# A change to a kernel

A Trainium2 kernel in Tile. Each change is traced through the code before it is run; then its result is given, and at the end why.

## The inputs

From the reference program:

~~~python
D_MODEL = 1024
BATCH = 1
SEQ = 512
DEPTH = 2
HEAD_DIM = 64
N_RET_HEADS = 6
N_ATTN_HEADS = 6
N_GMLP_GROUPS = 4
GMLP_GROUP_DIM = 64
RET_WIDTH = N_RET_HEADS * HEAD_DIM
ATTN_WIDTH = N_ATTN_HEADS * HEAD_DIM
GMLP_WIDTH = N_GMLP_GROUPS * GMLP_GROUP_DIM
MIX_WIDTH = RET_WIDTH + ATTN_WIDTH + GMLP_WIDTH
IN_PROJ_WIDTH = 4 * RET_WIDTH + 3 * ATTN_WIDTH + 2 * GMLP_WIDTH
RET_CHUNK = 128
GMLP_CHUNK = 128
DILATED_PATTERNS = ((128, 1), (512, 4), (2048, 16))
ROPE_THETA = 10000.0
FFN_HIDDEN = ((8 * D_MODEL + 3 * 256 - 1) // (3 * 256)) * 256
EPS = 1e-6
MEM_LEN = 256
N_EVEN = (DEPTH + 1) // 2
N_ODD = DEPTH // 2
A_HEADS = 4
A_WIDTH = D_MODEL // 2
HEAD_DIM_2 = A_WIDTH // A_HEADS
IDX_HEADS = 16
IDX_DIM = 64
TOPK_MAX = 256
Q_BLOCK = 128
ROPE_THETA_2 = 500000.0
POOL_WINDOWS = (2, 4, 8, 16)
B_WIDTH = D_MODEL - A_WIDTH
POOL_GROUP = B_WIDTH // len(POOL_WINDOWS)
AB_SIZES = (A_WIDTH, A_WIDTH, A_WIDTH, B_WIDTH, IDX_HEADS * IDX_DIM, IDX_HEADS, IDX_DIM)
def setup_inputs(seed=0):
    out = dict(first_inputs(seed))
    for name, value in second_inputs(seed + 1).items():
        if name != "x":
            out[name + "_2"] = value
    return out
def setup_inputs(seed=0):
    import zlib
    import numpy as np
    out = dict(_drawn_inputs(seed))
    spreads = {}
    factors = {'norm_cross_2': 8.0,
     'norm_mem_2': 8.0,
     'a_q_norm_2': 8.0,
     'a_k_norm_2': 8.0,
     'pool_scale_2': 3.923,
     'conv_b_in_2': 8.0,
     'conv_dw_b_2': 5.724,
     'conv_ln_g_2': 3.648,
     'conv_ln_b_2': 8.0,
     'cross_q_norm_2': 8.0,
     'cross_k_norm_2': 8.0}
    for name, (base, spread) in spreads.items():
        noise = np.random.default_rng([zlib.crc32(name.encode()), seed]).standard_normal(out[name].shape)
        drawn = base * np.exp(spread * noise) if base else spread * noise
        out[name] = __import__('jax').numpy.asarray(drawn.astype(out[name].dtype))
    for name, factor in factors.items():
        out[name] = (out[name] * factor).astype(out[name].dtype)
    return out
~~~

## The kernel

This version passes the check below. Parts that the changes do not touch are left out, as marked.

~~~python
# ... lines 1 to 5 stand in the diff
import concourse.bass as bass
import concourse.tile as tile
from concourse import mybir
from concourse._compat import with_exitstack
F32 = mybir.dt.float32
F32R = mybir.dt.float32r
I32 = mybir.dt.int32
AF = mybir.ActivationFunctionType
OP = mybir.AluOpType
AX = mybir.AxisListType
PSUM = bass.MemoryType.PSUM
P = 128
T = 512
NT = 4
D = 1024
KD = 8
DEPTH = 2
# ... lines 23 to 30 left out
TAPS = 31
LAG = 3
DX = (3.0, 6.0, 13.0, 16.0, 2.0)
DR = (3.7, 1.4)
DT = (3.5, 2.6, 3.5, 2.6)
ORD = (1, 0, 0)
LEAD = (8, 9, 8, 8, 8, 8)
LOAD = 1.5 / D
DO = (3.2, 6.4, 9.0, 11.0)
DC = (3.2, 6.4, 9.0, 13.0)
DF = (2.9, 5.6, 7.8, 9.8)
BURST = 100
TAIL_PUMP = 2
# ... lines 44 to 57 stand in the diff
AT_ROPE = (1.5, 8.5)
DS = (3.0, 0.3, 0.55, 96.0, 2.2)
MEM_AT = -8
# ... lines 61 to 73 stand in the diff
def _weight_tiles(a):
    def moving(w):
        for i in range(4):
            yield _rows(w, 2 * i, 2)
    def by_rows(w):
        for k in range(w.shape[0] // P):
            yield w[k * P:(k + 1) * P]
    def pairs(w0, w1):
        for n in range(w0.shape[1] // P):
            yield _rows(w0[:, n * P:(n + 1) * P], 0, KD)
            yield _rows(w1[:, n * P:(n + 1) * P], 0, KD)
    for l in range(DEPTH):
        for name, n in CHUNKS_1:
            yield from moving(a["w_in"][l][:, COLS_1[name]:COLS_1[name] + n])
        w = a["w_out"][l]
        yield from by_rows(np.concatenate([w[384:768], w[768:1024], w[0:384]]))
        yield from pairs(a["w_gate_up"][l][:, :NF * P], a["w_gate_up"][l][:, NF * P:])
        yield from by_rows(a["w_down"][l])
    for l in range(DEPTH):
        wk, wv = a["cross_wk_2"][l], a["cross_wv_2"][l]
        if l == 0:
            w = a["w_in_ab_2"][0]
            yield from moving(w[:, 2048:2432])
            yield from moving(w[:, 2432:2816])
            yield from moving(np.concatenate([w[:, 2816:3072], w[:, 3088:3152], w[:, 3072:3088]], axis=1))
            for g in range(4):
                yield _rows(w[:, 1536 + g * P:1536 + (g + 1) * P], 0, KD)
            for c in range(3):
                yield from moving(w[:, c * 512:(c + 1) * 512])
# ... lines 103 to 116 stand in the diff
            yield from moving(a["cross_wq_2"][l][:, c * 512:(c + 1) * 512])
        yield from by_rows(a["cross_wo_2"][l])
        yield from pairs(a["ffn_w_gate_2"][l], a["ffn_w_up_2"][l])
        yield from by_rows(a["ffn_w_down_2"][l])
def _constants():
    p = np.arange(P)[:, None]
    c = np.arange(T)[None, :]
    delta = p + 384 - c
    mult = (delta <= 128).astype(int) + (delta % 4 == 0) + (delta % 16 == 0)
    mult = np.where(delta >= 0, mult, 0)
    dmask = np.where(mult > 0, 8.0 * np.log(np.maximum(mult, 1)), NEG)
    cmask = np.where(delta >= 0, 0.0, NEG)
    gamma = 1.0 - 2.0 ** (-5.0 - np.arange(6))
    at = (P * np.arange(NT)[None, :, None] + p[:, :, None]).astype(np.float64)
# ... lines 131 to 134 left out
    def tables(rot):
        half = rot // 2
        inv = f(500000.0) ** (-np.arange(half, dtype=f) * f(2.0) / f(rot))
        ang = np.arange(T, dtype=f)[:, None] * inv[None, :]
        cos = np.cos(ang).reshape(NT, P, half).transpose(1, 0, 2)
        sin = np.sin(ang).reshape(NT, P, half).transpose(1, 0, 2)
# ... lines 141 to 144 left out
    out = {
        "ident": np.eye(P), "dmask": dmask, "cmask": cmask, "rgq": gamma ** at, "rgk": gamma ** -at / 8.0, "pair": pair, "tril": tril,
# ... lines 147 to 149 left out
    return {k: np.ascontiguousarray(v, dtype=np.float32) for k, v in out.items()}
class _Clock:
    def __init__(self):
        self.now = 0.0
        self.heap = []
        self.n = 0
    def at(self, us, fn):
        self.n += 1
        heapq.heappush(self.heap, (self.now + us, self.n, fn))
    def due(self):
        while self.heap and self.heap[0][0] <= self.now:
            heapq.heappop(self.heap)[2]()
    def run(self, steps):
        for us, fn in steps:
            self.due()
            fn()
            self.now += us
    def until(self, reached):
        while not reached():
            self.step()
    def step(self):
        t, _, fn = heapq.heappop(self.heap)
        self.now = max(self.now, t)
        fn()
    def drain(self):
        while self.heap:
            self.step()
class _Weights:
    def __init__(self, nc, raw, hl, src, widths, depth, slots, clock):
        self.clock, self.ready, self.arrival, self.lead = clock, 0.0, {}, LEAD[0]
        self.nc, self.raw, self.hl, self.src = nc, raw, hl, src
        self.widths = widths
        self.offs = np.concatenate([[0], np.cumsum([abs(w) for w in widths])]) * P
        self.depth, self.slots = depth, slots
        self.loaded = self.split = self.taken = self.released = 0
        self.r, self.t = {}, {}
        self.low = nc.vector
# ... lines 187 to 192 left out
            self.r[j] = self.raw.tile([P, D], F32, tag="raw", name="raw")
# ... lines 194 to 198 left out
    def pump(self, most=BURST, force=False):
# ... lines 200 to 218 left out
    def get(self):
        j = self.taken
        self.taken += 1
        while j not in self.t and self.widths[j] > 0:
            self.pump(1, True)
        w = self.widths[j]
        if w < 0:
            self.split += 1
            return self.r.pop(j)[:, :-w], None
        t = self.t.pop(j)
        return t[:, 0, :w], t[:, 1, :w]
# ... lines 230 to 232 left out
def tile_mixers(ctx: ExitStack, tc: tile.TileContext, a: dict, widths: list, out: bass.AP):
    nc = tc.nc
    V, S, G, PE = nc.vector, nc.scalar, nc.gpsimd, nc.tensor
    ctx.enter_context(tc.manual_schedule())
    def pool(name, **kw):
        return tc.tile_pool(name=name, bufs=1, reuse_waits="tile", **kw)
    base = ctx.enter_context(pool("base"))
    psum = ctx.enter_context(pool("psum", space=PSUM))
    def load(pl, name, src=None, shape=None, dtype=F32, tag=None):
# ... lines 242 to 250 left out
    xh = base.tile([P, KD, T], F32R, name="xh")
    xl = base.tile([P, KD, T], F32R, name="xl")
    ident = base.tile([P, P], F32, name="ident")
# ... lines 254 to 262 left out
        def tile(self, shape, dtype, tag, name):
            return base.tile(shape, dtype, tag=tag, name=name, bufs=self.bufs)
    X = _Clock()
    W = _Weights(nc, _Bufs(3), _Bufs(8), a["ws"], widths, 3, 8, X)
    def load_x(t):
        nc.sync.dma_start(x[:, t, :], a["x"][t * P:(t + 1) * P, :])
    def bank(i):
        return psum.tile([P, T], F32, tag=f"b{i}", name=f"b{i}")
# ... lines 271 to 275 left out
        return base.tile([P, n], F32, tag=f"sm{n}", name=name, bufs=8 if n <= 4 else 3)
    def mm3(o, lh, ll, rh, rl, first, last):
        PE.matmul(o, lh, rh, start=first, stop=False)
        PE.matmul(o, lh, rl, start=False, stop=False)
        PE.matmul(o, ll, rh, start=False, stop=last)
    def rsqrt(dst, src, eps):
        n = src.shape[-1]
        G.tensor_scalar(dst, src, float(eps), 0.0, op0=OP.add, op1=OP.add)
        G.tensor_tensor(dst, dst, nhalf[:, :n], op=OP.pow)
    def split_from(dh, dl, src, low=None):
# ... lines 286 to 308 left out
        V.scalar_tensor_tensor(xn, x[:, t, :], r, gains["next"], op0=OP.mult, op1=OP.mult)
# ... lines 310 to 313 left out
    def settle(t, bk, post, last, banks, delays):
# ... lines 315 to 325 left out
        def add():
            for h in range(2):
                hs = slice(h * T, (h + 1) * T)
                if post:
                    V.scalar_tensor_tensor(tmp[:, hs], bk[h], r, gains["post"][:, hs], op0=OP.mult, op1=OP.mult)
                else:
                    V.tensor_add(x[:, t, hs], x[:, t, hs], bk[h])
            if post:
                V.tensor_add(x[:, t, :], x[:, t, :], tmp)
            if last:
                nc.sync.dma_start(out[t * P:(t + 1) * P, :], x[:, t, :])
            else:
                later(1, sq)
# ... lines 339 to 344 left out
        def tr():
# ... lines 346 to 353 left out
    def g1(key, ts, n, banks, held, evac, fetch=True, free=True, src=None, pump=None):
        sh, sl = src or (xh, xl)
        st = {}
# ... lines 357 to 386 left out
    def g1_all(chunks, pend, evacs):
        held = {}
        key, n = chunks[0]
        steps = []
# ... lines 391 to 400 left out
    def out_product(sh, sl, post, before=None, last=False, held=None, delays=None, order=tuple(range(KD)), flip=0):
        W.lead = LEAD[5]
        held, st = dict(held or {}), {}
        steps = []
        def step(t, k):
            def go():
                if k == order[0]:
                    st[t] = [bank(2 * ((t + flip) % 2)), bank(2 * ((t + flip) % 2) + 1)]
                if k not in held:
                    held[k] = W.get()
                wh, wl = held[k]
                for h in range(2):
                    hs = slice(h * T, (h + 1) * T)
                    mm3(st[t][h], sh[:, k, cols(t)], sl[:, k, cols(t)], wh[:, hs], wl[:, hs], k == order[0], k == order[-1])
                if t == NT - 1:
                    W.done()
                if ORD[2]:
                    W.pump()
                if k == order[-1]:
                    settle(t, st[t], post, last, (4 + 2 * (t % 2), 5 + 2 * (t % 2)), delays or DO)
                W.pump()
            return (1.3, go)
        for t in range(NT):
            for k in order:
                steps.append((0, (lambda t=t, k=k: before(t, k))) if before else (0, lambda: None))
                steps.append(step(t, k))
        return steps, [turn_of(NT - 1)]
    def ffn(pend, post, nxt, last=False):
        W.lead = LEAD[1]
        steps, st = [], {}
        pl_cm = pool("ffn")
        pl = pl_cm.__enter__()
        if not post:
            pl.tile([P, 48], F32, name="line")
# ... lines 435 to 470 left out
        steps[8] = (steps[8][0], lambda f=steps[8][1]: (nxt(), f()))
# ... lines 472 to 479 left out
        acc = {}
# ... lines 481 to 524 left out
    def rope_tables():
# ... lines 526 to 532 left out
        G.tensor_scalar(n, n, 12582912.0, 0.0, op0=OP.add, op1=OP.add)
        G.tensor_scalar(n, n, -12582912.0, 0.0, op0=OP.add, op1=OP.add)
        c1 = 6.28125
# ... lines 536 to 547 left out
    def hybrid(l, pend):
        W.lead = LEAD[0]
        cm = pool("hybrid")
        pl = cm.__enter__()
# ... lines 552 to 559 left out
        late = {}
# ... lines 561 to 573 left out
        def rope(key):
            def one(t, b):
# ... lines 576 to 587 left out
                def tr():
# ... lines 589 to 706 left out
        def retain(pr):
            if pr == 0:
                late["ret"] = pl.tile([P, 3, NT, P], F32, tag="ak", name="yret")
# ... lines 710 to 742 left out
        def gates(ts, bs_):
            if ts[0] == 0:
                late["rg"] = pl.tile([P, NT, 384], F32, tag="aq", name="srg")
# ... lines 746 to 765 left out
        def turn(t):
# ... lines 767 to 777 left out
        steps = g1_all(CHUNKS_1, pend, evacs)
# ... lines 779 to 782 left out
        steps.insert(len(pend) + 16 + 40, (0, start_ret))
        X.run(steps)
        o_steps, pend = out_product(xh, xl, True)
        X.run(o_steps)
        cm.__exit__(None, None, None)
        return pend
    def next_gains(nxt, post):
        def go():
            gain("next", nxt, "g0")
# ... lines 792 to 795 left out
    def first(t):
        trs[t] = norm(t, (4 + 2 * (t % 2), 5 + 2 * (t % 2)))
    def second():
        trs[1]()
        W.pump(1, True)
        first(3)
    load_x(0)
    gain("next", a["g_mix_pre"][0], "g0")
    nc.sync.dma_start(ident, a["ident"])
# ... lines 805 to 812 left out
    first(0)
    W.pump(1, True)
    trs[0]()
    W.pump(1, True)
    first(1)
    W.pump(1, True)
    def tables():
        W.pump(1, True)
        first(2)
# ... lines 822 to 824 left out
    pend = [second, lambda: trs[2](), lambda: trs[3]()]
    for l in range(DEPTH):
        pend = hybrid(l, pend)
        nxt = a["g_mix_pre"][1] if l == 0 else a["norm_mix_2"][0]
        pend = ffn(pend, True, next_gains(nxt, a["g_ffn_post"][l]))
    cm1.__exit__(None, None, None)
    cm2 = pool("second")
    p2 = cm2.__enter__()
    def memory_kv(l, pl, kv, temp):
        mem = {}
        def prepare():
            g2 = pl.tile([P, 2, 256], F32, tag="pool_w", name="g2")
            gk, gq = g2[:, 0], g2[:, 1]
            mem["g"] = gk
            kv["k"] = kv["pool"].tile([P, KD, 256], F32, tag="kt", name="kt")
            kv["v"] = kv["pool"].tile([P, 2, D], F32, tag="vt", name="vt")
            nc.sync.dma_start(gk, rows_of(a["cross_k_norm_2"][l]))
# ... lines 842 to 849 stand in the diff
        def norm_mem(t):
            m = base.tile([P, D], F32, tag="xn", name="mem", bufs=2)
            nc.sync.dma_start(m, a["mem"][t * P:(t + 1) * P, :])
            def go():
                ss, r = small(2), small(1)
                for h in range(2):
                    junk = temp()
                    S.activation(junk, m[:, h * T:(h + 1) * T], AF.Square, scale=1.0 / 32.0, accum_out=ss[:, h:h + 1])
                G.tensor_scalar(r, ss[:, 0:1], ss[:, 1:2], EPS, op0=OP.add, op1=OP.add)
                G.tensor_tensor(r, r, nhalf[:, :1], op=OP.pow)
# ... lines 860 to 867 stand in the diff
        def k_evac(c):
            def one(t, b):
                ss, r = small(2), small(2)
                kn = base.tile([P, D], F32, tag="xn", name="kn", bufs=2)
                for h in range(2):
                    hs = slice(256 * h, 256 * h + 256)
                    S.activation(kn[:, hs], b[:, hs], AF.Square, scale=1.0 / 16.0, accum_out=ss[:, h:h + 1])
                rsqrt(r, ss, EPS)
                X.at(3.0, lambda: two(t, b, r, kn))
            def two(t, b, r, kn):
                for h in range(2):
# ... lines 879 to 888 stand in the diff
                    X.at(3.4 if l else 2.5, lambda t=t, b=b: one(t, b))
            return evac
        def v_evac(c):
            def one(t, b):
                S.copy(kv["v"][:, t, c * T:(c + 1) * T], b)
            def evac(ts, bs_):
                for t, b in zip(ts, bs_):
                    X.at(3.4 if l else 2.5, lambda t=t, b=b: one(t, b))
            return evac
        steps, held = [], {}
# ... lines 899 to 905 stand in the diff
            def mk(made=made, n=n, ev=ev):
                if not made:
                    made.extend(g1(("kv", l, n), (0, 1), T, (2, 3) if n % 2 else (0, 1), held, ev,
                                   src=(mem["h"], mem["l"])))
# ... lines 910 to 916 stand in the diff
        pl = cm.__enter__()
        cmask, qcos, qsin, cnt = (load(pl, k) for k in ("cmask", "qcos", "qsin", "cnt"))
        pw = load(pl, "pool_w")
        psc = load(pl, "pool_scale")
        gq = pl.tile([P, P], F32, name="aqn")
        gk = pl.tile([P, P], F32, name="akn")
        nc.sync.dma_start(gq, rows_of(a["a_q_norm_2"][0]))
        nc.sync.dma_start(gk, rows_of(a["a_k_norm_2"][0]))
        pl.tile([P, 40], F32, name="line")
        iqh = pl.tile([P, 8, T], F32R, tag="iq", name="iqh")
        iql = [pl.tile([P, 4, T], F32R, tag=k, name="iql") for k in ("kT", "v")]
        ikh = pl.tile([P, T], F32R, name="ikh")
        ikl = pl.tile([P, T], F32R, tag="pt", name="ikl", bufs=2)
# ... lines 930 to 932 left out
        late = {}
        def fresh(name):
            if name not in late:
                late[name] = pl.tile([P, 4, T], F32, tag=name, name=name)
            return late[name]
        rq = pl.tile([P, NT, 4], F32, name="rq")
        ypool = kv["pool"].tile([P, 4, T + 16], F32, tag="kt", name="ypool")
        def temp(name="s"):
            return pl.tile([P, T + 16], F32, tag="s", name=name, bufs=3)
        def wide(name):
            return base.tile([P, D], F32, tag="xn", name=name, bufs=2)
        def rot(z, zo, n, half, cos, sin, t):
            r = pl.tile([P, 2, 4, 2, 16], F32, tag="rot", name="rot")
            r = r.rearrange("p a b c d -> p a (b c d)")
            v1, v2 = (r[:, i, :n * 2 * half].rearrange("p (h two d) -> p h two d", two=2, d=half) for i in range(2))
            z = z[:, :, :2 * half].rearrange("p h (two d) -> p h two d", two=2)
            zo = zo[:, :, :2 * half].rearrange("p h (two d) -> p h two d", two=2)
            V.tensor_mul(v1, z, cos[:, t, None, None, :].to_broadcast([P, n, 2, half]))
            V.tensor_mul(v2, z[:, :, ::-1, :], sin[:, t, None, :, :].to_broadcast([P, n, 2, half]))
            V.tensor_add(zo, v1, v2)
        def turn(src, n, dst, t, delay):
            def tr():
                o = bank(6)
                for j in range(n):
                    PE.transpose(o[:, cols(j)], src[:, cols(j)], ident)
                dst(blocks(o))
            X.at(delay, tr)
# ... lines 960 to 964 left out
        def idx(c):
            def evac(t, b):
                w = temp("iq")
# ... lines 968 to 970 left out
                if c == 2:
                    S.copy(w[:, 320:384], w[:, 256:320])
                    S.activation(iw[:, t, :], b[:, 320:336], AF.Copy, scale=1.0 / 32.0)
# ... lines 974 to 986 left out
        def heads(key):
# ... lines 988 to 1006 left out
            def rest(t, b, w, w4, r):
                if key == "k":
                    for h in range(4):
                        V.scalar_tensor_tensor(w[:, cols(h)], b[:, cols(h)], r[:, h:h + 1], gk,
                                               op0=OP.mult, op1=OP.mult)
                rot(w4, w4, 4, 16, qcos, qsin, t)
                dst = qT if key == "q" else fresh("kT")
                turn(w, 4, lambda o: S.copy(dst[:, :, cols(t)], o), t, DT[2] + DT[3] * (t % 2))
            return each(evac)
        def score(t, h):
# ... lines 1017 to 1022 left out
            acc = cmask[:, 384 - P * t:512] if h == 0 else mask[t]
# ... lines 1024 to 1031 left out
        prob, pt, oacc, ready = {}, {}, {}, set()
        def attend(i):
            j = i - LAG
            if 0 <= j < 16:
# ... lines 1036 to 1038 left out
                for b in range(t + 1):
                    PE.transpose(o[:, cols(b)], sc[:, cols(b)], ident)
                pt[j] = pl.tile([P, T], F32, tag="pt", name="pt", bufs=2)
                S.copy(pt[j][:, :P * (t + 1)], o[:, :P * (t + 1)])
            if i < 16:
                t, h = units[i]
                n = P * (t + 1)
                s = bank(4 + i % 2)
                PE.matmul(s[:, :n], qT[:, h, cols(t)], late["kT"][:, h, :n], start=True, stop=True)
                sc = temp("sc")
                st = small(4)
                m = mask[t] if t else cmask[:, 384:512]
                V.tensor_tensor_reduce(sc[:, :n], s[:, :n], m, 1.0, -3e38, OP.add, OP.max, accum_out=st[:, 0:1])
                V.tensor_scalar(st[:, 1:2], st[:, 0:1], -1.0, rq[:, t, h:h + 1], op0=OP.mult, op1=OP.mult)
                S.activation(sc[:, :n], sc[:, :n], AF.Exp, scale=rq[:, t, h:h + 1], bias=st[:, 1:2],
                             accum_out=st[:, 2:3])
                V.reciprocal(st[:, 3:4], st[:, 2:3])
                V.tensor_scalar(sc[:, :n], sc[:, :n], st[:, 3:4], None, op0=OP.mult)
                prob[i] = sc
            j = i - LAG - 1
            if 0 <= j < 16:
                t, h = units[j]
                if h == 0:
                    oacc[t] = bank(7)
                q = pt.pop(j)
                for b in range(t + 1):
                    PE.matmul(oacc[t][:, cols(h)], late["v"][:, b, cols(h)], q[:, cols(b)], start=b == 0, stop=b == t)
                if h == 3:
                    ready.add(t)
                    split_from(xh[:, 0:4, cols(t)], xl[:, 0:4, cols(t)], blocks(oacc.pop(t)))
        def pooled(g):
            def go():
                b = bank(2 * (g % 2))
                wh, wl = (blocks(w) for w in W.get())
                for k in range(KD):
                    mm3(b, wh[:, k], wl[:, k], xh[:, k, :], xl[:, k, :], k == 0, k == KD - 1)
                W.done()
                W.pump()
                u = ypool[:, g, :]
                G.memset(u[:, 0:16], 0.0)
                def sums():
                    s0 = temp("s0")
                    S.copy(u[:, 16:], b)
                    cur, w, alt = u, 1, None
                    while w < POOL_W[g]:
                        nx = s0 if cur is u else (temp("s1") if cur is s0 and w == 2 else alt)
                        alt = cur if cur is not u else None
                        lo = 16 - (POOL_W[g] - 2 * w)
                        G.tensor_add(nx[:, lo:], cur[:, lo:], cur[:, lo - w:T + 16 - w])
                        cur, w = nx, 2 * w
                    X.at(1.4 * (g + 1), lambda: centre(cur))
                def centre(cur):
                    head = small(16)
                    V.tensor_mul(head, cur[:, 16:32], cnt[:, g, :])
                    V.tensor_sub(head, head, u[:, 16:32])
                    V.scalar_tensor_tensor(u[:, 16:], cur[:, 16:], 1.0 / POOL_W[g], u[:, 16:], op0=OP.mult, op1=OP.subtract)
                    V.tensor_copy(u[:, 16:32], head)
                    X.at(6.0, mixg)
                def mixg():
                    o = bank(7)
                    PE.matmul(o, pw[:, g, :], u[:, 16:], start=True, stop=True)
# ... lines 1100 to 1106 stand in the diff
            prepare()
            norm_mem(0)
            norm_mem(1)
        def after_index():
            W.low = G
            us, cs = DS[0], 0.0
            for t in range(1, NT):
                for h in range(16):
                    X.at(us, lambda t=t, h=h: score(t, h))
                    us += DS[1] * (t + 1)
                cs = max(cs, us + 1.0)
# ... lines 1118 to 1122 left out
            gain("next", a["norm_cross_2"][0], "g0")
        steps.append((0, after_index))
        steps += [pooled(g) for g in range(4)]
        held = {}
        f = 0
        for key in ("q", "k", "v"):
            for pr in range(2):
                steps += g1(key, (2 * pr, 2 * pr + 1), T, (2 * f, 2 * f + 1), held, evacs[key], fetch=pr == 0, free=pr == 1)
                f ^= 1
        steps.insert(MEM_AT, (0, mem_start))
        def pool_out():
            for t in range(NT):
                split_from(xh[:, 4:8, cols(t)], xl[:, 4:8, cols(t)], ypool[:, :, 16 + P * t:16 + P * t + P])
        steps.append((0, pool_out))
        def low(i):
            W.low = G if i < LOW_S[0] or i < LOW_S[1] and i % 2 else V
            W.lead = LOW_S[2] if W.low is G else LOW_S[3]
        for i, step in enumerate(kv_steps, -1):
            steps += [(0, lambda i=i: low(i)), step]
        X.run(steps)
        W.low = V
        def before(t, k):
            if k == 0:
                X.until(lambda: t in ready)
        o_steps, pend = out_product(xh, xl, False, before, order=(4, 5, 6, 7, 0, 1, 2, 3))
        X.run(o_steps)
        cm.__exit__(None, None, None)
        return pend
    def cross(l, pend, kv):
        W.lead = LEAD[3]
        kt, vt = kv["k"], kv["v"]
        cm = pool("cross")
        pl = cm.__enter__()
        pl.tile([P, 48], F32, name="line")
# ... lines 1157 to 1165 left out
        def evac(c):
            def go(t, b):
# ... lines 1168 to 1174 left out
                def tr():
# ... lines 1176 to 1188 left out
        def scores(c, t):
# ... lines 1190 to 1199 left out
            for h in range(2):
                S.activation(p[:, h, :], s[:, 256 * h:256 * h + 256], AF.Exp, scale=r[:, h:h + 1],
                             bias=st[:, 2 + h:3 + h], accum_out=st[:, 4 + h:5 + h])
# ... lines 1203 to 1206 left out
        def weights(c, t):
            p = prob.pop((c, t))
            o = bank(6)
            for h in range(2):
                for m in range(2):
                    PE.transpose(o[:, cols(2 * h + m)], p[:, h, cols(m)], ident)
            q = pl.tile([P, T], F32, tag="pt", name="pt", bufs=2)
            S.copy(q, o)
            pt[c, t] = q
        def values(c, t):
            q = pt.pop((c, t))
            o = bank(7)
            for h in range(2):
                for dc in range(2):
                    for m in range(2):
                        v0 = 512 * c + 256 * h + 128 * dc
                        PE.matmul(o[:, cols(2 * h + dc)], vt[:, m, v0:v0 + P], q[:, cols(2 * h + m)], start=m == 0, stop=m == 1)
            split_from(yh[:, 4 * c:4 * c + 4, cols(t)], yl[:, 4 * c:4 * c + 4, cols(t)], blocks(o))
        steps = g1_all([(0, T), (1, T)], pend, {0: evac(0), 1: evac(1)})
        for c in range(2):
            X.at(AT_K[c], lambda c=c: split_keys(c))
        X.at(18.0, lambda: gain("next", a["norm_ffn_2"][l], "g0"))
        X.run(steps)
        def before(t, k):
            if t == 1 and k == KD - 1:
                X.drain()
        o_steps, pend = out_product(yh, yl, False, before)
        X.run(o_steps)
        cm.__exit__(None, None, None)
        return pend
    def conv(pend, kv):
        W.lead = LEAD[4]
        cm = pool("conv")
        pl = cm.__enter__()
        cb = load(pl, "conv_b")
        dw = load(pl, "conv_w")
        db, lg, lb = (load(pl, k) for k in ("conv_dw_b", "conv_ln_g", "conv_ln_b"))
        PAD = TAPS - 1
        y = pl.tile([P, KD, T], F32, name="y")
        hp = pl.tile([P, KD, T + PAD], F32, name="hp")
        G.memset(hp[:, :, 0:PAD], 0.0)
        ones = pl.tile([P, P], F32, name="ones")
        hb = pl.tile([P, KD], F32, name="hb")
        G.memset(ones, 1.0 / D)
        V.tensor_scalar(hb, cb[:, KD:], 0.5, None, op0=OP.mult)
        V.tensor_scalar(dw, dw, 0.5, None, op0=OP.mult)
        st = {}
        HALF = (slice(0, 256), slice(256, 512))
        def temp(n=T):
            return pl.tile([P, n], F32, tag="s", name="s", bufs=3)
        def evac(g, c0, c1):
            ab, gb = st[g]
            n = c1 - c0
            th = pl.tile([P, T], F32, tag="th", name="th")
            av = pl.tile([P, T], F32, tag="av", name="av")
            S.activation(th[:, :n], gb[:, c0:c1], AF.Tanh, scale=0.5, bias=hb[:, g:g + 1])
            S.activation(av[:, :n], ab[:, c0:c1], AF.Identity, bias=cb[:, g:g + 1])
            V.scalar_tensor_tensor(hp[:, g, PAD + c0:PAD + c1], th[:, :n], 1.0, av[:, :n], op0=OP.add, op1=OP.mult)
# ... lines 1265 to 1291 stand in the diff
                    if e or len(seen) == WAYS:
                        break
            return min(found)[2] if found else None
        def feed(us):
            for e in range(2):
                busy[e] = max(busy[e], X.now)
            busy[int(W.low is G)] += T_SPLIT[int(W.low is G)] * (W.splits - busy["split"])
            busy["split"] = W.splits
            moved = True
            while moved:
                moved = False
                for e in (1, 0):
                    i = choose(e, X.now + us)
# ... lines 1305 to 1388 stand in the diff
                    mm3(st[g][j][:, c0:c1], wh[:, k], wl[:, k], xh[:, k, c0:c1], xl[:, k, c0:c1], k == 0, k == KD - 1)
                feed(5.2)
                if j == 1:
                    evac(g, c0, c1)
                    if c1 == T:
                        taps(g)
                if free:
                    st.pop((g, j))
                    W.done()
                W.pump()
            return (24 * 0.42e-3 * (c1 - c0), go)
        def spread(half, g):
            if g == 0:
                st["var"] = bank(7)
            sq = temp(256)
            V.tensor_sub(y[:, g, HALF[half]], y[:, g, HALF[half]], st["mu", half][:, 0:256])
            S.activation(sq, y[:, g, HALF[half]], AF.Square)
            st["sq", g] = sq
        def total(half, g):
            sq = st.pop(("sq", g))
            for t in range(2):
                c = 16 * t + 2 * g
                PE.matmul(st["var"][:, c:c + 2], sq[:, cols(t)], ones[:, 0:2], start=True, stop=True)
# ... lines 1412 to 1414 left out
                rsqrt(r, vs, EPS)
                st["r"] = r
        def across():
            st["rb"] = bank(6)
            for t in range(2):
                PE.transpose(st["rb"][:, cols(t)], st["r"][:, t:t + 1].to_broadcast([P, P]), ident)
        def scale(half, g):
            w = st["w", g] = temp(256)
            V.tensor_mul(y[:, g, HALF[half]], y[:, g, HALF[half]], st["rb"][:, 0:256])
            S.activation(w, y[:, g, HALF[half]], AF.Silu, scale=lg[:, g:g + 1], bias=lb[:, g:g + 1])
            S.copy(xh[:, g, HALF[half]], w)
# ... lines 1426 to 1434 stand in the diff
                if g < KD:
# ... lines 1436 to 1496 stand in the diff
    for l in range(DEPTH):
        kvc = pool("kv", side="right")
        kv = {"pool": kvc.__enter__()}
        pend = (sparse if l == 0 else conv)(pend, kv)
        pend = cross(l, pend, kv)
        kvc.__exit__(None, None, None)
        last = l == DEPTH - 1
        nxt = None if last else next_gains(a["norm_mix_2"][1], None)
        pend = ffn(pend, False, nxt or (lambda: None), last)
    X.drain()
    cm2.__exit__(None, None, None)
def _arrays(a):
    a = {k: np.asarray(v) for k, v in a.items()}
    tiles, widths = [], []
    for t in _weight_tiles(a):
        t, plain = t if isinstance(t, tuple) else (t, False)
        tiles.append(np.ascontiguousarray(t))
        widths.append(-t.shape[1] if plain else t.shape[1])
# ... lines 1515 to 1517 left out
    r["mem"] = a["mem_2"][0]
# ... lines 1519 to 1527 left out
    r["conv_w"] = a["conv_dw_w_2"][0].reshape(TAPS, KD, P).transpose(2, 1, 0)
    for k in ("conv_dw_b", "conv_ln_g", "conv_ln_b"):
        r[k] = a[k + "_2"].reshape(KD, P).T
    return {k: np.ascontiguousarray(v) for k, v in r.items()}, widths
def kernel(**inputs):
    import concourse.bacc as bacc
    from concourse.bass_utils import run_bass_kernel_spmd
# ... lines 1535 to 1537 left out
    for name, v in data.items():
        arrays[f"in_{name}"] = v
        aps[name] = nc.dram_tensor(f"in_{name}", v.shape, mybir.dt.from_np(v.dtype), kind="ExternalInput").ap()
    out = nc.dram_tensor("out_0", (T, D), F32, kind="ExternalOutput").ap()
# ... lines 1542 to 1545 left out
~~~

## The check

Each version is built for the chip and then run in the instruction-level simulator with its race detector on. The run must end, and the outputs must be finite and agree with the reference within bounds. A version can fail by a data race, a semaphore race, a deadlock, NaN or inf, wrong values, a read of memory that it has not written, or a refusal by the build. The simulator fills memory that was never written with NaN and refuses most reads of bytes that still belong to an earlier tile. Tile gives a tile its slot at its first write; tiles of one tag take their slots in the order in which the code first writes them, while other ready work may be reordered; a deadlock over slots is found when the kernel is built.

## Change 1, to the kernel above

~~~diff
--- before.py
+++ after.py
@@ -1,5 +1,4 @@
 import heapq
-import itertools
 import math
 from contextlib import ExitStack
 import numpy as np
@@ -44,14 +43,11 @@
 LOW_F = ()
 LOW_1 = tuple((t, i) for t in range(4) for i in range(4))
 PUMP_1 = (1, 1, 1, 1)
-PLAIN_KV = (1,)
-NPOOL = (13,) * 6
+NPOOL = (11,) * 6 + (6, 6)
 NPE = 14
-KV_LN = 10
-KV_OUT = 12
-AT_B = 14.0
-AT_PE = (1, 5)
-T_TAP = (0.72, 1.35)
+KV_LN = 13
+AT_PE = 12
+T_TAP = (0.78, 1.35)
 T_SAME = 0.12
 WAYS = 2
 T_SPLIT = (1.2, 2.4)
@@ -61,13 +57,9 @@
 LOW_S = (8, 12, 8, 6)
 DM = (7, 2, 4, 1, 2)
 AT_K = (1.0, 10.0)
-KB = (0, 1)
 DA = (1.0, 1.8, 3.0, 5.0)
 DG = (1.5, 0.1, 5.0, 1.2)
 D_FIRST = (6.0, 2.0)
-AHEAD = 6
-LOW = (1, 0) * 4
-FILL = 6
 def _rows(w, k0, nk):
     n = w.shape[1]
     return w[k0 * P:(k0 + nk) * P].reshape(nk, P, n).transpose(1, 0, 2).reshape(P, nk * n)
@@ -103,14 +95,11 @@
         else:
             w = a["conv_w_in_2"][0]
             yield from pairs(w[:, :D], w[:, D:])
-        out = by_rows(a["conv_w_out_2"][0]) if l else iter(())
-        for _ in range(AHEAD if l else 0):
-            yield next(out)
-        for i, w in enumerate((wk[:, :512], wk[:, 512:], wv[:, :512], wv[:, 512:])):
-            for t in moving(w):
-                yield t, l in PLAIN_KV
-                yield from itertools.islice(out, 1)
-        if l == 0:
+        for w in (wk[:, :512], wk[:, 512:], wv[:, :512], wv[:, 512:]):
+            yield from moving(w)
+        if l:
+            yield from by_rows(a["conv_w_out_2"][0])
+        else:
             w = a["w_out_ab_2"][0]
             yield from by_rows(np.concatenate([w[512:], w[:512]]))
         for c in range(2):
@@ -842,8 +831,8 @@
             nc.sync.dma_start(gq, rows_of(a["cross_q_norm_2"][l]))
             V.tensor_mul(gk, gk, gq)
             gain("mem", a["norm_mem_2"][l], "g1")
-            if l in PLAIN_KV:
-                mem["h"], mem["l"] = pl.tile([P, KD, 256], F32, tag="iq", name="mem"), None
+            if l:
+                mem["h"], mem["l"] = xh[:, :, 256:512], xl[:, :, 256:512]
             else:
                 m = pl.tile([P, 2, KD, 256], F32R, tag="iq", name="mem")
                 mem["h"], mem["l"] = m[:, 0], m[:, 1]
@@ -860,8 +849,11 @@
                 def scale():
                     V.scalar_tensor_tensor(m, m, r, gains["mem"], op0=OP.mult, op1=OP.mult)
                     tr = transposer(m, t, (mem["h"], mem["l"]), (6, 6) if l else (6, 7))
+                    if l:
+                        kv["turn", t] = tr
+                        return
                     for half in range(2):
-                        X.at(12.0 + 14.0 * t + 7.0 * half if l else DM[2] + DM[3] * half + DM[4] * t,
+                        X.at(DM[2] + DM[3] * half + DM[4] * t,
                              lambda half=half: (tr((half,)), mem.update(n=mem.get("n", 0) + 1)))
                 X.at(2.0 if l else DM[1], scale)
             X.at(7.0 if l else DM[0], go)
@@ -879,10 +871,11 @@
                     hs = slice(256 * h, 256 * h + 256)
                     V.scalar_tensor_tensor(kn[:, hs], b[:, hs], r[:, h:h + 1], mem["g"], op0=OP.mult, op1=OP.mult)
                 def tr():
-                    o = bank(6 + t * KB[l])
+                    o = bank(6)
                     for j in range(4):
                         PE.transpose(o[:, cols(j)], kn[:, cols(j)], ident)
                     S.copy(kv["k"][:, 4 * c:4 * c + 4, cols(t)], blocks(o))
+                    mem["k"] = mem.get("k", 0) + 1
                 X.at(3.0, tr)
             def evac(ts, bs_):
                 for t, b in zip(ts, bs_):
@@ -899,7 +892,7 @@
         if not l:
             steps.append((0, lambda: X.until(lambda: mem.get("n") == 4)))
         def lazy(i, mk):
-            steps.append(((16 if l in PLAIN_KV else 12) * 0.215, lambda: mk()[i][1]()))
+            steps.append((12 * 0.215, lambda: mk()[i][1]()))
         for n in range(4):
             made = []
             ev = k_evac(n) if n < 2 else v_evac(n - 2)
@@ -910,7 +903,7 @@
                 return made
             for i in range(4):
                 lazy(i, mk)
-        return steps, prepare, norm_mem
+        return steps, prepare, norm_mem, lambda: mem.get("k") == 4
     def sparse(pend, kv):
         W.lead = LEAD[2]
         cm = pool("sparse")
@@ -1100,7 +1093,7 @@
                     S.activation(u[:, 16:], o, AF.Copy, scale=psc[:, g:g + 1])
                 X.at(5.1, sums)
             return (24 * 0.215, go)
-        kv_steps, prepare, norm_mem = memory_kv(0, pl, kv, lambda: temp()[:, :T])
+        kv_steps, prepare, norm_mem, _ = memory_kv(0, pl, kv, lambda: temp()[:, :T])
         evacs = {"i0": idx(0), "i1": idx(1), "i2": idx(2), "q": heads("q"), "k": heads("k"), "v": heads("v")}
         steps = g1_all([(k, n) for k, _, n in CHUNKS_2], pend, evacs)
         def mem_start():
@@ -1265,27 +1258,30 @@
         queue = ([], [])
         vq, gq = queue
         busy = {0: 0.0, 1: 0.0, "split": W.splits}
-        ends, begin, at = {}, {}, {"last": None}
+        ends, begin, at, acc = {}, {}, {"last": None}, {}
+        where = {g: 4 + g % 2 for g in range(KD - 2)} | {KD - 2: 7, KD - 1: 6}
         def start(e, item):
-            g, phase = item[:2]
-            return max(busy[e], X.now, ends.get(g, 1e9) if phase else begin[g])
+            g, kind = item[:2]
+            return max(busy[e], X.now, ends.get(g, 1e9) if kind else begin[g])
         def tap(e, i=0):
             q = queue[e]
-            g, phase, n, f = q[i]
-            if phase:
-                while any(it[0] == g and not it[1] for it in queue[1 - e]):
-                    tap(1 - e, next(i for i, it in enumerate(queue[1 - e]) if it[0] == g))
+            g, kind, n, f = q[i]
+            if kind:
+                while any(it[0] == g for it in gq):
+                    tap(1, next(i for i, it in enumerate(gq) if it[0] == g))
             q.pop(i)
             f()
-            busy[e] = start(e, (g, phase)) + T_TAP[e] * n + (T_SAME if not e and at["last"] == g else 0.0)
+            busy[e] = start(e, (g, kind)) + T_TAP[e] * n + (T_SAME if not e and at["last"] == g else 0.0)
             if not e:
                 at["last"] = g
-            if not phase and not any(it[0] == g and not it[1] for it in q):
+            elif not any(it[0] == g for it in q):
                 ends[g] = busy[e]
         def choose(e, before):
             seen, found = set(), []
             for i, it in enumerate(queue[e]):
                 if it[0] not in seen:
+                    if any(where[it[0]] == where[g] for g in seen):
+                        break
                     seen.add(it[0])
                     if start(e, it) < before:
                         found.append((max(start(e, it), busy[e]), not e and it[0] == at["last"], i))
@@ -1305,84 +1301,64 @@
                     if i is not None:
                         tap(e, i)
                         moved = True
+        def pool_tap(g, j, first):
+            if first:
+                G.tensor_scalar(y[:, g, :], hp[:, g, j:j + T], dw[:, g, j:j + 1], db[:, g:g + 1], op0=OP.mult, op1=OP.add)
+            else:
+                m = pl.tile([P, T], F32, tag="m", name="m", bufs=4)
+                S.activation(m, hp[:, g, j:j + T], AF.Copy, scale=dw[:, g, j:j + 1])
+                G.tensor_add(y[:, g, :], y[:, g, :], m)
+        def dve_tap(g, j, first):
+            i, w = hp[:, g, j:j + T], dw[:, g, j:j + 1]
+            if first:
+                acc[g] = bank(where[g])
+                V.tensor_scalar(acc[g], i, w, None, op0=OP.mult)
+            else:
+                V.scalar_tensor_tensor(acc[g], i, w, acc[g], op0=OP.mult, op1=OP.add)
+        def join(g):
+            V.tensor_add(y[:, g, :], y[:, g, :], acc.pop(g))
+            joined.add(g)
+            ready.extend(((0, g), (1, g)))
         def taps(g):
-            n = NPOOL[min(g, KD - 3)]
-            def pool_tap(j, first, last):
-                if first:
-                    G.tensor_scalar(y[:, g, :], hp[:, g, j:j + T], dw[:, g, j:j + 1], db[:, g:g + 1], op0=OP.mult, op1=OP.add)
-                else:
-                    m = pl.tile([P, T], F32, tag="m", name="m", bufs=3)
-                    S.activation(m, hp[:, g, j:j + T], AF.Copy, scale=dw[:, g, j:j + 1])
-                    G.tensor_add(y[:, g, :], y[:, g, :], m)
-                if last:
-                    ready.extend(((0, g), (1, g)))
-            def dve_tap(j, first, last):
-                o, i, w = y[:, g, :], hp[:, g, j:j + T], dw[:, g, j:j + 1]
-                if first:
-                    V.tensor_scalar(o, i, w, db[:, g:g + 1], op0=OP.mult, op1=OP.add)
-                else:
-                    V.scalar_tensor_tensor(o, i, w, o, op0=OP.mult, op1=OP.add)
-                if last:
-                    ready.extend(((0, g), (1, g)))
-            if g >= KD - 2:
-                return
-            begin[g] = X.now + 7.5
-            swap = g % 2 == (g > 1)
-            if swap:
-                on_v, on_g = range(TAPS - n), range(TAPS - n, TAPS)
-            else:
-                on_v, on_g = range(n, TAPS), range(n)
-            items = [(g, int(swap), 1, lambda j=j: pool_tap(j, j == 0, j == TAPS - 1)) for j in on_g]
-            if g == 0:
-                st["pool"] = items
-            else:
-                gq.extend(items + st.pop("pool", []))
-            items = [(g, int(not swap), 1, lambda j=j: dve_tap(j, j == 0, j == TAPS - 1)) for j in on_v]
-            if g == 0:
-                vq.extend(items)
-            elif not swap:
-                st["items"] = items
-                if g == 1:
-                    vq.extend(st.pop("items"))
-            else:
-                vq.extend(items + st.pop("items"))
+            n = NPOOL[g]
+            begin[g] = X.now + 3.0
+            gq.extend((g, 0, 1, lambda j=j: pool_tap(g, j, j == TAPS - n)) for j in range(TAPS - n, TAPS))
+            if g < KD - 2:
+                rest(g, 0)
+        def rest(g, j0):
+            vq.extend((g, 0, 1, lambda j=j: dve_tap(g, j, j == 0)) for j in range(j0, TAPS - NPOOL[g]))
+            vq.append((g, 1, 1, lambda: join(g)))
         def diagonals(g):
             st["dg", g] = d = []
-            for i, tag in enumerate(("s", "s", "s", "th")):
-                d.append(pl.tile([P, 4, P], F32, tag=tag, name="dg", bufs=3 if tag == "s" else 1))
-                V.tensor_tensor(d[i], ident[:, None, :].to_broadcast([P, 4, P]),
-                                dw[:, g, 4 * i:4 * i + 4, None].to_broadcast([P, 4, P]), op=OP.mult)
-        def by_diagonals(g):
-            d = st.pop(("dg", g))
-            o = bank(7)
-            for j in range(NPE):
-                PE.matmul(o, d[j // 4][:, j % 4], hp[:, g, j:j + T], start=j == 0, stop=j == NPE - 1)
-            def rest(j, c0, c1):
-                V.scalar_tensor_tensor(y[:, g, c0:c1], hp[:, g, j + c0:j + c1], dw[:, g, j:j + 1], y[:, g, c0:c1],
-                                       op0=OP.mult, op1=OP.add)
-                if j == TAPS - 1:
-                    ready.extend((half, g) for half in range(2) if c0 <= 256 * half < c1)
-            X.at(NPE * 0.86 - 1.0, lambda: S.activation(y[:, g, :], o, AF.Identity, bias=db[:, g:g + 1]))
-            begin[g] = X.now + NPE * 0.86 + 2.0
-            if g == KD - 1:
-                for half in range(2):
-                    (vq, late)[half].extend((g, 0, 0.6, lambda j=j, h=HALF[half]: rest(j, h.start, h.stop))
-                                            for j in range(NPE, TAPS))
-            else:
-                vq.extend((g, 0, 1, lambda j=j: rest(j, 0, T)) for j in range(NPE, TAPS))
-        ready, late = [], []
+            for i in range((NPE + 3) // 4):
+                d.append(pl.tile([P, 4, P], F32, tag="dg", name="dg", bufs=4))
+                for j in range(4 * i, min(4 * i + 4, NPE)):
+                    S.activation(d[i][:, j - 4 * i], ident, AF.Copy, scale=dw[:, g, j:j + 1])
+        def by_diagonals(g, j0, j1):
+            d = st["dg", g]
+            if j0 == 0:
+                acc[g] = bank(where[g])
+            for j in range(j0, j1):
+                PE.matmul(acc[g], d[j // 4][:, j % 4], hp[:, g, j:j + T], start=j == 0, stop=j == NPE - 1)
+            if j1 == NPE:
+                begin[g] = X.now + (j1 - j0) * 0.86 + 0.5
+                rest(g, NPE)
+        ready, joined = [], set()
         def means(all_=False):
             for half, g in list(ready) if all_ else st.pop("ready", []):
-                if g == 0:
+                if not {KD - 4, KD - 3} <= joined:
+                    break
+                if ("mu", half) not in st:
                     st["mu", half] = bank(4 + half)
-                PE.matmul(st["mu", half][:, 0:256], ones, y[:, g, HALF[half]], start=g == 0, stop=g == KD - 1)
+                n = st["n", half] = st.get(("n", half), 0) + 1
+                PE.matmul(st["mu", half][:, 0:256], ones, y[:, g, HALF[half]], start=n == 1, stop=n == KD)
                 ready.remove((half, g))
             st["ready"] = list(ready)
         def prod(g, j, c0, c1, fetch, free):
             def go():
                 if fetch:
                     if j == 0:
-                        st[g] = [bank(2 * (g % 3)), bank(2 * (g % 3) + 1)]
+                        st[g] = [bank(2 * (g % 2)), bank(2 * (g % 2) + 1)]
                     st[g, j] = W.get()
                 wh, wl = (blocks(w) for w in st[g, j])
                 for k in range(KD):
@@ -1426,9 +1402,6 @@
         def apply(half, g):
             h = HALF[half]
             V.tensor_sub(xl[:, g, h], st.pop(("w", g)), xh[:, g, h].bitcast(F32))
-        def rest(n):
-            for _ in range(min(n, len(late))):
-                late.pop(0)[3]()
         def norm_half(half, step, fill=()):
             ops = []
             for g in range(KD + 1):
@@ -1436,61 +1409,58 @@
                     ops.append(lambda g=g: spread(half, g))
                 if g:
                     ops.append(lambda g=g: total(half, g - 1))
-            n = (len(fill) + 1) // 2
-            ops[8:8] = [f for _, f in fill[:n]]
-            def middle():
-                for _, f in fill[n:]:
-                    f()
-                rest(FILL)
-                across()
-            ops.append(middle)
+            for i, (_, f) in enumerate(fill):
+                ops.insert(4 + 4 * i, f)
+            ops.append(across)
             for g in range(KD + 2):
                 if g < KD:
-                    ops.append(lambda g=g: (scale(half, g), rest(g > 1)))
+                    ops.append(lambda g=g: scale(half, g))
                 if g > 1:
                     ops.append(lambda g=g: apply(half, g - 2))
+                ops.append(W.pump)
             if half:
                 ops.append(lambda: st.update(normed=True))
             for i, f in enumerate(ops):
                 X.at(step * i, f)
-        kv_steps, prepare, norm_mem = memory_kv(1, pl, kv, temp)
+        kv_steps, prepare, norm_mem, turned_k = memory_kv(1, pl, kv, temp)
         steps = [prod(g, j, 0, 256, True, False) for g in range(2) for j in range(2)]
         steps += [(0.9, p) for p in pend]
         steps += [prod(g, j, 256, 512, False, True) for g in range(2) for j in range(2)]
         steps.append((0, lambda: (prepare(), norm_mem(0), norm_mem(1))))
         steps += [prod(g, j, 0, 512, True, True) for g in range(2, KD) for j in range(2)]
-        def low(i):
-            W.low = (V, G)[LOW[i]] if i < 8 else V
-        st["out"] = {}
-        def hold(n):
-            for i in range(len(st["out"]), min(n, KD)):
-                st["out"][i] = W.get()
+        steps.insert(-1, (0, lambda: diagonals(KD - 2)))
+        def beside(us, f):
+            steps.append((us, lambda: (means(), feed(us), f())))
+        def diagonal_steps(g, between=()):
+            cut = [NPE * i // 4 for i in range(5)]
+            for i in range(4):
+                if between:
+                    beside(0.5, between[i])
+                beside(0.86 * (cut[i + 1] - cut[i]), lambda i=i: by_diagonals(g, cut[i], cut[i + 1]))
+        diagonal_steps(KD - 2, [lambda t=t, h=h: kv["turn", t]((h,)) for t in range(2) for h in range(2)])
         for i, (us, f) in enumerate(kv_steps[:KV_LN]):
-            for g in (KD - 2, KD - 1):
-                if i == AT_PE[g - KD + 2]:
-                    steps.append((0, lambda g=g: diagonals(g)))
-                if i == AT_PE[g - KD + 2] + 1:
-                    steps.append((NPE * 0.86, lambda g=g: (means(), feed(NPE * 0.86), by_diagonals(g))))
-            steps.append((us, lambda us=us, f=f, i=i: (hold(AHEAD + i), low(i), means(), feed(us), f())))
+            if i == AT_PE - 4:
+                steps.append((0, lambda: diagonals(KD - 1)))
+            if i == AT_PE:
+                steps.append((0, lambda: X.until(turned_k)))
+                diagonal_steps(KD - 1)
+            beside(us, f)
         X.at(20.0, lambda: gain("next", a["norm_cross_2"][1], "g0"))
         X.run(steps)
         for e in (1, 0):
             while queue[e]:
                 tap(e)
-        X.drain()
+        means()
         means(True)
-        norm_half(0, 0.0, kv_steps[KV_LN:KV_OUT])
+        W.low = G
+        norm_half(0, 0.45, kv_steps[KV_LN:])
         X.drain()
         W.low = V
-        rest(1000)
-        X.at(AT_B, lambda: means(True))
-        X.at(AT_B, lambda: norm_half(1, 0.0))
+        norm_half(1, 0.55)
         def before(t, k):
             if t == 1 and k == KD - 1:
                 X.until(lambda: "normed" in st)
-            if t == 2 and k == 0:
-                X.run(kv_steps[KV_OUT:])
-        o_steps, pend = out_product(xh, xl, False, before, held=st["out"], delays=DC, flip=1)
+        o_steps, pend = out_product(xh, xl, False, before, delays=DC, flip=1)
         X.run(o_steps)
         cm.__exit__(None, None, None)
         return pend
~~~

### Trace

1. Hunks in order.
 - The `itertools` import goes. `NPOOL` becomes 11 six times, then 6, 6; `KV_LN` is 13, `AT_PE` 12; the plain and ahead constants go.
 - Weight stream for `l == 1`: wk, wv, then `conv_w_out`, all split.
 - `memory_kv(1)`: the memory goes to `xh/xl[:, :, 256:512]` instead of tag `iq`; transposes are deferred as `kv["turn", t]`; k transposes use bank 6 only and count in `mem["k"]`; a fourth return value is added.
 - Conv taps: DVE accumulates in PSUM (`where`: banks 4, 5, 7, 6), Pool in `y`, and `join` adds them. `m` has 4 bufs; new tag `dg` has 4. Product banks become `2 * (g % 2)`.
 - `means` counts; `norm_half` takes fills and pumps; the step list and tail are rewritten.

2. Removed names. Do printed users of `PLAIN_KV`, `KB`, `AHEAD`, `LOW`, `FILL`, `KV_OUT`, `AT_B`, `late` or `hold` remain? Every printed use is on a removed line. `_arrays` still accepts a bare tile through `isinstance(t, tuple)`. Both callers of `memory_kv` unpack four values. Closed.

3. Weight order. Consumers in conv: 16 pair tiles, 16 kv tiles, then 8 output rows in `out_product`. `kv_steps` for l=1 has no `until` step, so 4 chunks × 4 = 16 entries; 13 run in `steps` and 3 as fills, and `X.drain()` follows before `out_product` calls `W.get`. The stream matches. `held=st["out"]` is gone, and `dict(held or {})` starts empty. The pump body is left out.

4. Memory in `xh`. Question: is the right half overwritten while conv products still need it? `steps` puts all `prod` calls before `diagonal_steps(KD - 2, [... kv["turn", t] ...])`; the last reader is `prod(7, 1)`, emitted earlier, so Tile holds the write behind those reads. Are the turns defined by then? `norm_mem` schedules `go` at 7.0 and `scale` 2.0 later; 12 products at about 5.16 us give 62 us. They are. The k and v products read the written half, all emitted after the turns. `norm_half(0)` writes only columns 0:256 while the fills read 256:512; `norm_half(1)` starts after the drain. Dtype is F32R and shape `[P, KD, 256]`, as `m[:, 0]` has for l=0. The body of `transposer` is left out; the l=0 path passes it the same kind of pair.

5. Tag `xn`, 2 bufs. The two `mem` tiles live until the turns. `kn` is first written by `k_evac`, after the turns. The pends run before `norm_mem`. No request comes before a release. Closed.

6. Tap coverage. g=0..5: Pool j=20..30, DVE 0..19. g=6, 7: PE 0..13, DVE 14..24 from `rest(g, NPE)`, Pool 25..30. Each totals 31. Bias enters once, in the Pool's first tap `j == TAPS - n`. The first DVE tap j=0 overwrites the bank; for g=6, 7 PE's `start=j == 0` does. Nothing unwritten is read.

7. `join`. It needs Pool's share of `y` emitted. `tap` with `kind` 1 runs every `gq` item of that g first, and `ends[g]` is set when the last goes. `start` then finds it. `acc.pop(g)` follows all DVE taps, since a group's items stand in order and `choose` takes only its first. Operands: `scalar_tensor_tensor` has one SBUF tensor and one PSUM tensor, and `tensor_add` one of each. The Trainium skill's PSUM page allows VectorE one PSUM tensor input and 4-byte writes; both hold. Pool touches only `y`, `hp` and `m`, all SBUF.

8. Banks 4 and 5. g=0, 2, 4 share 4; g=1, 3, 5 share 5. Could g=2 start before g=0 joins, blocking DVE on itself? `choose` breaks at a group whose `where` equals one already seen, and g=0 stays ahead in the queue until its `join` is popped. The final flush uses i=0, in order. `mu` takes 4 and 5 only once `{4, 5} <= joined`; both joins are then emitted, and in-order banks imply 0..3 joined also. Closed.

9. Bank 7 and 6. For g=6, bank 7 accumulates in parts, cuts 0, 3, 7, 10, 14; the turns between use `(6, 6)`. A group open in bank 7 is unaffected by transposes in bank 6, since the Trainium skill's PSUM page limits the clear to the output's bank. For g=7 on bank 6, the rivals are k transposes: `X.until(turned_k)` waits for 2 chunks × 2 t = 4, all scheduled by step 7's evac, before step 12. The heap therefore holds them and does not run empty. Between the parts of g=7 only v evacuations, `gain` and taps can run. `var` (7) and `rb` (6) come after the flush emits joins 6 and 7.

10. Products on banks 0..3. g=2 takes 0, 1 after `evac(0, 256, 512)` is emitted; g=7 uses 2, 3. kv chunk 0 uses 0, 1 and chunk 1 uses 2, 3 after `evac(7)`. v chunk 3 (banks 2, 3) is evacuated inside the drain, before `out_product` t=0 takes 2, 3. Closed.

11. Diagonals. NPE=14 gives four tiles, the last with blocks 0 and 1 written; `d[j // 4][:, j % 4]` for j=12, 13 reads those. `diagonals(7)` at i=8 re-requests the 4 `dg` slots; all reads for g=6 were emitted before kv step 0. `Copy` with a `[P,1]` scale is a form `pool_tap` already has on ScalarE.

12. `means`. Each half receives 8 entries, start at n=1, stop at n=8. `break` leaves entries in `ready`; `means(True)` after all joins empties it. A double issue would need an entry in two lists, but the list is consumed and `ready.remove` runs per matmul. Closed.

13. `norm_half(1, 0.55)` beside `out_product`. mu1 in bank 5 is last read by `spread(1, 7)` near 8 us; settle of t=0 wants banks 4 and 5 after about 9.1 us plus its delays. `rb` in bank 6 is last read by `scale(7)`, op 36, near 20 us; settle of t=1 (banks 6, 7) is scheduled after `X.until(normed)`, about 23 us. Settle's own delays are left out, but they only add. t=2 reads half 1 after `normed`. Tag `s`: at `scale(g)` the live tiles are g, g-1, g-2, so 3 of 3. Closed.

14. Space: `dg` +8 KiB, `m` +2 KiB, `iq` −8 KiB, so +2 KiB net in conv. The base pool is partly left out, so the total cannot be formed.

15. Weighing. No fault was met. The riskiest new access is the memory written into `xh[:, :, 256:512]`; it closes because the turns follow every `prod`, and half 1 is rewritten only after `X.drain()`. Remaining doubt is the 2 KiB and the unseen `transposer` and `pump` bodies. The forecast is a pass.

Verdict before the run: it passes the check (chance of passing: 86 in 100).

### Result

The version passed the check. It also gave the right result on a Trainium2 chip.

## Why change 1 passed

A near version deadlocked:

~~~text
DeadlockException: Deadlock detected!
Tile raw_16767 (needed by I-16768, InstDMACopy from kernel.py::184) is waiting for a slot of tag 'raw' (without tag= or offset=, a tile's tag is its name) of pool 'base' (bufs=3); all of that tag's slots are held by raw_16635, raw_16683, raw_16701.
Tile b6_16722 (needed by I-16723, InstMatmult from kernel.py::876) is waiting for a slot of tag 'b6' (without tag= or offset=, a tile's tag is its name) of pool 'psum' (bufs=1); all of that tag's slots are held by b6_16709.
If the tiles on a line above must be live at the same time, raise bufs= for their tag or give some of them another tag.
  line 1510, in kernel: with tile.TileContext(nc) as tc:
~~~

From that version to this one:

~~~diff
--- before.py
+++ after.py
@@ -46,6 +46,6 @@
 NPOOL = (11,) * 6 + (6, 6)
 NPE = 14
-KV_LN = 12
-AT_PE = 11
+KV_LN = 13
+AT_PE = 12
 T_TAP = (0.78, 1.35)
 T_SAME = 0.12
@@ -876,4 +876,5 @@
                         PE.transpose(o[:, cols(j)], kn[:, cols(j)], ident)
                     S.copy(kv["k"][:, 4 * c:4 * c + 4, cols(t)], blocks(o))
+                    mem["k"] = mem.get("k", 0) + 1
                 X.at(3.0, tr)
             def evac(ts, bs_):
@@ -903,5 +904,5 @@
             for i in range(4):
                 lazy(i, mk)
-        return steps, prepare, norm_mem
+        return steps, prepare, norm_mem, lambda: mem.get("k") == 4
     def sparse(pend, kv):
         W.lead = LEAD[2]
@@ -1093,5 +1094,5 @@
                 X.at(5.1, sums)
             return (24 * 0.215, go)
-        kv_steps, prepare, norm_mem = memory_kv(0, pl, kv, lambda: temp()[:, :T])
+        kv_steps, prepare, norm_mem, _ = memory_kv(0, pl, kv, lambda: temp()[:, :T])
         evacs = {"i0": idx(0), "i1": idx(1), "i2": idx(2), "q": heads("q"), "k": heads("k"), "v": heads("v")}
         steps = g1_all([(k, n) for k, _, n in CHUNKS_2], pend, evacs)
@@ -1422,5 +1423,5 @@
             for i, f in enumerate(ops):
                 X.at(step * i, f)
-        kv_steps, prepare, norm_mem = memory_kv(1, pl, kv, temp)
+        kv_steps, prepare, norm_mem, turned_k = memory_kv(1, pl, kv, temp)
         steps = [prod(g, j, 0, 256, True, False) for g in range(2) for j in range(2)]
         steps += [(0.9, p) for p in pend]
@@ -1442,4 +1443,5 @@
                 steps.append((0, lambda: diagonals(KD - 1)))
             if i == AT_PE:
+                steps.append((0, lambda: X.until(turned_k)))
                 diagonal_steps(KD - 1)
             beside(us, f)
~~~

The easiest place to break is bank 6. `where` puts group 7's accumulator there from `by_diagonals(7, 0, 3)` until `join(7)`, and the k transposes also request `bank(6)`. Both are single-slot tag `b6`, requested in code order. A transpose emitted after `acc[7]` is requested but before `join(7)` waits for a slot that only later code frees.

`steps.append((0, lambda: X.until(turned_k)))` keeps all four transposes ahead. If chunk 1's evac comes in kv step 7 (those `g1` lines are left out), its chain is 3.4 + 3.0 + 3.0 us, but `due` runs only at step starts, 2.58 us apart. `one` then runs 5.16 us after step 7, `two` at 10.32, and `tr` is due at 13.32. Step 12 starts at 12.90, so `AT_PE = 12` alone would still be too early by this count (not run).

The near version had `AT_PE = 11` and no wait: its accumulation began at 10.32, and `tr` fell between its parts. The message shows a Matmult at the transpose line needing `b6`, held by `b6_16709`, likely `acc[7]`. The `raw` wait is likely downstream. The rule comes from the code and the message: under `manual_schedule`, a one-slot tag whose next tile is first written before code on the same engine that the release of the held tile needs deadlocks at build.

The trace in hindsight. The forecast was right. Step 9 decided it: the wait on `turned_k` precedes the accumulator in bank 6.

Step 2, "Every printed use is on a removed line", is false for `late`: `hybrid` and `sparse` still use it, each with its own `late = {}`. Step 7, "Pool touches only `y`, `hp` and `m`", omits `dw` and `db`, both SBUF. Step 9, "only v evacuations, `gain` and taps can run", is false too: each `beside` also calls `means()`, whose matmuls go to banks 4 and 5, and `gain` is due 20 us after the run begins, long before group 7's parts. Neither touches bank 6's order. Step 13's "near 8 us" holds: `spread(1, 7)` is op 13, due at 13 × 0.55 = 7.15 us, and fires at the 1.3 us step start at 7.8 us.

Steps 3, 4, 13 and 14 left `pump`, `transposer`, settle's delays and part of the base pool unseen; the run settles the space and those bodies for this build. Step 9 also rests on the left-out `g1` lines for when evac is called.

To carry over. When a change keeps a long accumulation in a one-slot PSUM tag that timed callbacks also request, check that every such callback is emitted before the accumulator's first write or after its last reader, counting that, outside `until` and `drain`, callbacks fire only at step starts.
